# A change to a kernel

A Trainium2 kernel in raw Bass. Each change is traced through the code before it is run; then its result is given, and at the end why.

## The inputs

From the reference program:

~~~python
D_MODEL = 2048
BATCH = 1
SEQ = 256
DEPTH = 1
D_FF = 5632
A_HEADS = 8
A_HEAD_DIM = 128
Q_LORA = 512
KV_LORA = 256
IDX_HEADS = 16
IDX_DIM = 128
TOPK_MAX = 256
Q_BLOCK = 128
B_HEADS = 8
B_HEAD_DIM = 128
CONV_WIDTH = 4
CHUNK = 64
B_WIDTH = B_HEADS * B_HEAD_DIM
D_MIX = A_HEADS * A_HEAD_DIM + B_WIDTH
IN_SPLITS = (Q_LORA, KV_LORA, IDX_DIM, IDX_HEADS, B_WIDTH, B_WIDTH, B_WIDTH, B_WIDTH, B_HEADS, B_HEADS)
D_IN = sum(IN_SPLITS)
DEEPNORM_ALPHA = (2.0 * DEPTH) ** 0.25
DEEPNORM_BETA = (8.0 * DEPTH) ** -0.25
EPS = 1e-6
kernel_name = 'hybrid_dsa_gdn_macaron_block'
~~~

The reference program's inputs, by name, type and shape:

~~~text
x: float32 [1, 256, 2048]
ffn1_w_gate: float32 [1, 2048, 5632]
ffn1_w_up: float32 [1, 2048, 5632]
ffn1_w_down: float32 [1, 5632, 2048]
ln1_g: float32 [1, 2048]
ln1_b: float32 [1, 2048]
w_in: float32 [1, 2048, 5024]
q_norm_g: float32 [1, 512]
kv_norm_g: float32 [1, 256]
w_uq: float32 [1, 512, 8, 128]
w_uk: float32 [1, 8, 128, 256]
w_uv: float32 [1, 8, 256, 128]
w_q_idx: float32 [1, 512, 2048]
k_idx_ln_g: float32 [1, 128]
k_idx_ln_b: float32 [1, 128]
conv_w: float32 [1, 4, 3072]
a_log: float32 [1, 8]
dt_bias: float32 [1, 8]
o_norm_g: float32 [1, 128]
w_out: float32 [1, 2048, 2048]
ln2_g: float32 [1, 2048]
ln2_b: float32 [1, 2048]
ffn2_w_gate: float32 [1, 2048, 5632]
ffn2_w_up: float32 [1, 2048, 5632]
ffn2_w_down: float32 [1, 5632, 2048]
ln3_g: float32 [1, 2048]
ln3_b: float32 [1, 2048]
~~~

## The kernel

This version passes the check below. Parts that the changes do not touch are left out, as marked.

~~~python
from contextlib import ExitStack
import concourse.bass as bass
from concourse import mybir
ALU = mybir.AluOpType
ACT = mybir.ActivationFunctionType
F32 = mybir.dt.float32
F32R = mybir.dt.float32r
I32 = mybir.dt.int32
AX_X = mybir.AxisListType.X
P = 128
BANK = 512
EPS = 1e-6
# ... lines 13 to 18 left out
KB = 1024
# ... lines 20 to 33 left out
        self.base = []
# ... lines 35 to 75 left out
def hybrid_block(nc, x, ffn1_w_gate, ffn1_w_up, ffn1_w_down, ln1_g, ln1_b, w_in, q_norm_g, kv_norm_g,
                 w_uq, w_uk, w_uv, w_q_idx, k_idx_ln_g, k_idx_ln_b, conv_w, a_log, dt_bias, o_norm_g,
                 w_out, ln2_g, ln2_b, ffn2_w_gate, ffn2_w_up, ffn2_w_down, ln3_g, ln3_b, out):
    T = x.shape[1] // P
# ... lines 80 to 85 left out
    AH, AD = w_uq.shape[2], w_uq.shape[3]
    ID = k_idx_ln_g.shape[1]
    IH = w_q_idx.shape[2] // ID
    BH = a_log.shape[1]
    BD = o_norm_g.shape[1]
    BW = BH * BD
    TAPS = conv_w.shape[1]
    S = T * P
# ... lines 94 to 96 left out
    Z_COLS = BW + 2 * BH
    CONV_TILES = 3 * BW // P
# ... lines 99 to 124 left out
    with ExitStack() as ctx:
        base = 16512
# ... lines 127 to 129 left out
        def mz(name, kb, shape, dt=F32):
            return at(name, MZ + int(kb * KB), shape, dt)
# ... lines 132 to 140 left out
        qkvT = mz("qkvT", 0, [P, CONV_TILES, S])
        zab = mz("zab", 24, [P, T, Z_COLS])
        lat = mz("lat", 32.5, [P, T, A_COLS])
# ... lines 144 to 150 stand in the diff
        wuv = mz("wuv", 90.5, [P, AH, RT, AD])
        qidxT = mz("qidxT", 66.5, [P, IH, S])
        th = mz("th", 66.5, [P, 4, S])
# ... lines 154 to 174 left out
        vb = mz("vb", 50.5, [P, T, BH, BD])
        kbeg = mz("kbeg", 58.5, [P, T, BH, BD])
        kdec = mz("kdec", 66.5, [P, T, BH, BD])
        aiT = mz("aiT", 74.5, [P, T, BH, P])
        aT = mz("aT", 82.5, [P, T, BH, P])
        sqs = mz("sqs", 33, [P, 2, BANK])
        dT = mz("dT", 90.5, [P, T, BH, P])
        xinv = mz("xinv", 90.5, [P, T, BH, P])
        kbT = mz("kbT", 33, [P, T, BH, P])
        yinv = mz("yinv", 33, [P, T, BH, P])
# ... lines 185 to 193 stand in the diff
        ktok = at("ktok", base + 80 * KB, [P, T, BH, BD])
        cz = base + 204 * KB
        ident = at("ident", cz, [P, P])
# ... lines 197 to 217 left out
        acc0 = psum("acc0", [P, 2, BANK])
        acc1 = psum("acc1", [P, 2, BANK])
        tp = psum("tp", [P, 4, BANK])
# ... lines 221 to 227 left out
        sem = Sems()
# ... lines 229 to 233 left out
        def wait(eng, s, value):
            if not (isinstance(value, int) and value <= 0):
                eng.wait_ge(s, value)
        def load_unit(sp, p, it, u, src):
            s = ring_place(u, st.phases[p].units, RAW_SLOTS)
            free = st.freed(p, it, u, RAW_SLOTS)
            if free is not None:
                wait(sp, lo_done, free)
            sp.dma_start(raw[:, s, :, 0:src.shape[2]], src).then_inc(raw_loaded[s], 16)
# ... lines 243 to 258 left out
        def unit_mm(pe, p, it, u, acc, free, n_chunk, moving, stat, kt0, first, last, a_done=None):
# ... lines 260 to 263 left out
            for half in range(2):
# ... lines 265 to 276 left out
                else:
                    for c in range(2):
                        cols = slice((2 * half + c) * P, (2 * half + c) * P + P)
                        o = acc[:, half, c * S:c * S + S]
                        for k in range(UNIT_KT):
# ... lines 282 to 285 left out
                            pe.matmul(o, whi[:, s, k, cols], lo, start=False, stop=False,
                                      skip_group_check=True)
                            ins = pe.matmul(o, wlo[:, s, k, cols], hi, start=False, stop=end,
                                            skip_group_check=True)
# ... lines 290 to 377 left out
        def norm_quarter(dve, e, q):
            cols = slice(q * BANK, q * BANK + BANK)
# ... lines 380 to 542 left out
        def into_resid(dve, p, c, scale, in_phase):
            cols = bass.ds(c * BANK, BANK)
            for t in range(T):
# ... lines 546 to 557 left out
                dve.bn_stats(where, resid[:, t, cols]).then_inc(sem("stats"), 1)
        def ffn_dve(dve, f, last):
            def gate_up(c, prev):
# ... lines 561 to 564 left out
                for u in range(LEAD, 2 * KU + LEAD):
# ... lines 566 to 570 left out
                    if u == KU + 1:
                        dve.wait_ge(sem("tanh_gate"), c + (f * GATE_CHUNKS + 1))
                        for t in range(T):
                            dve.scalar_tensor_tensor(out=gated[:, t], in0=gated[:, t], scalar=1.0, in1=acc0[:, t],
                                                     op0=ALU.add, op1=ALU.mult).then_inc(acc0_free[t], 1)
# ... lines 576 to 590 left out
        NEG = -1e30
        SOFTMAX = [(0, slice(0, AH)), (1, slice(0, AH // 2)), (1, slice(AH // 2, AH))]
# ... lines 593 to 595 left out
        CAUSAL_FILL, TAKEN = -3e38, -3.3e38
        G8 = BH // 2
        GROUPS = [(t, hh) for t in range(T) for hh in range(2)]
# ... lines 599 to 605 stand in the diff
            return small[:, NAMES.index(name)]
        def sm_group(name, t, hh):
            return sm(name)[:, t, G8 * hh:G8 * hh + G8].unsqueeze(2).to_broadcast([P, G8, P])
        def group(tile, t, hh):
            return tile[:, t, G8 * hh:G8 * hh + G8, :]
        def bankE(i):
            return (acc0, acc0, acc1, acc1)[i][:, i % 2]
        def bankF(i):
            return tp[:, i]
        def heads4(bank):
            return bank.rearrange("p (h c) -> p h c", h=G8)
# ... lines 617 to 620 left out
        def qT_of(h, t):
            return qkvT[:, h, t * P:t * P + P]
# ... lines 623 to 639 left out
        def mixer_pool(pool):
            pool.wait_ge(unit_used, st.index(WA, 0, 0))
            for dst, src, n in ((cq_g, q_norm_g, QR), (ckv_g, kv_norm_g, KR), (ki_g, k_idx_ln_g, ID),
                                (ki_b, k_idx_ln_b, ID)):
                pool.dma_start(dst[:], src.to_broadcast([P, n])).then_inc(sem("latent_gains"), 16)
            for dst, src, n in ((alog, a_log, BH), (dtb, dt_bias, BH), (og, o_norm_g, BD)):
                pool.dma_start(dst[:], src.to_broadcast([P, n])).then_inc(sem("delta_gains"), 16)
# ... lines 647 to 650 left out
            pool.tensor_scalar(rs[:, 0], ss[:, 0], 1.0 / QR, EPS, ALU.mult, ALU.add).then_inc(sem("lat_rs"), 1)
            pool.tensor_scalar(rs[:, 1], ss[:, 1], 1.0 / KR, EPS, ALU.mult, ALU.add).then_inc(sem("lat_rs"), 1)
            pool.tensor_scalar(rs[:, 2], kmv[:, :, 1], EPS, None, ALU.add).then_inc(sem("lat_rs"), 1)
# ... lines 654 to 669 stand in the diff
            for i in range(6):
                m = 1 << i
                v = pair_mask[:, i].rearrange("p (b h j) -> p b h j", h=2, j=m)
                mark(pool.memset(v[:, :, 1, :], 1.0))
# ... lines 674 to 688 stand in the diff
                v = pair_mask[:, i].rearrange("p (b h j) -> p b (h j)", h=2, j=m)
                views.append((m, P // (2 * m), v))
                keep(v, 0, [[-2 * m, P // (2 * m)], [0, 2 * m]], 1)
            pool.wait_ge(sem("masks"), marks[0])
            for m, nb, v in views:
                keep(v, m - 1, [[2 * m, nb], [0, 2 * m]], -1)
            assert marks[0] == MASKS
# ... lines 696 to 701 left out
            pool.tensor_scalar(qk, qk, 4 * EPS, None, ALU.add).then_inc(sem("qk_r"), 1)
# ... lines 703 to 721 left out
            pool.tensor_tensor(prob0[:], prob0[:], sel[:, 0, 0:P].unsqueeze(1).to_broadcast([P, AH, P]), ALU.add)\
                .then_inc(sem("att_sel0"), 1)
            pool.wait_ge(sem("factors"), 6)
            for n, (t, hh) in enumerate(GROUPS):
                pool.wait_ge(sem("ktok"), n + 1)
                pool.tensor_tensor(group(kb, t, hh), group(ktok, t, hh), sm_group("c1", t, hh), ALU.mult)\
                    .then_inc(sem("kb"), 1)
            pool.wait_ge(sem("pinv"), 1)
            pool.tensor_tensor(prob0[:], prob0[:], pinv[:, 0].unsqueeze(2).to_broadcast([P, AH, P]), ALU.mult)\
# ... lines 731 to 740 stand in the diff
                        pool.wait_ge(sem("kk_m"), n + 1)
                    else:
                        pool.wait_ge(sem("t1_ps"), 4 * (lvl - 2) + n + 1)
                    pool.tensor_tensor(group(lev, t, hh), group(aT, t, hh),
                                       pair_mask[:, lvl].unsqueeze(1).to_broadcast([P, G8, P]), ALU.mult)\
                        .then_inc(sem("lev"), 1)
                if lvl == 1:
                    for n, (t, hh) in enumerate(GROUPS):
                        pool.wait_ge(sem("vtok"), n + 1)
                        pool.tensor_tensor(group(vb, t, hh), group(vb, t, hh), sm_group("vbs", t, hh), ALU.mult)\
# ... lines 751 to 758 stand in the diff
                pool.tensor_tensor(ro, ro, half_neg[:, 0:BH], ALU.pow).then_inc(sem("o_r"), 1)
            pool.wait_ge(sem("y_lo"), 2)
# ... lines 761 to 767 stand in the diff
                for t in range(T):
                    if t == 0:
                        act.wait_ge(acc0a_done, c + (n0[p] + 1))
# ... lines 771 to 773 left out
                    act.activation(dst[:, t, bass.ds(c * w, w)], acc0[:, t, 0:w], ACT.Copy)\
# ... lines 775 to 795 left out
            def qkv_chunk(c, prev):
# ... lines 797 to 803 left out
                for half in range(2):
# ... lines 805 to 808 left out
                    act.activation(xs[:, 2 * half:2 * half + 2, TAPS - 1:], halves(acc0[:, half]), ACT.Copy)\
                       .then_inc(acc0_free[half], 1)
# ... lines 811 to 815 left out
            def zab_chunk(c, first):
                for u in range(LEAD, KU + LEAD):
                    split_hi(act, WC, c, u)
                    if u == 2 and first:
                        act.wait_ge(sem("lat_ps"), 1)
                        act.activation(cqT[:, :, 0, :], tp_pair(0), ACT.Copy).then_inc(sem("cqT_hi"), 1)
                    if u == 3 and first:
                        act.activation(ckvT[:], halves(tp[:, 2]), ACT.Copy).then_inc(sem("latT"), 1)
                        act.activation(kidxT[:], tp[:, 3, 0:S], ACT.Copy).then_inc(sem("latT"), 1)
# ... lines 825 to 831 left out
            def square_group(g):
                act.wait_ge(sem("qk_tok"), g + 1)
                wait(act, sem("qk_ss"), g - 1)
                act.activation(sqs[:, g % 2], tp[:, 2 + g % 2], ACT.Square).then_inc(sem("qk_sq"), 1)
            for p, dst, chunks in ((WQI, qidxT, QI_CHUNKS), (WUQ, qT, UQ_CHUNKS)):
                for u in range(LEAD, chunks * QU + LEAD):
# ... lines 838 to 842 left out
                    if p == WQI and u == 6:
                        act.wait_ge(sem("gate_act"), 1)
                        act.activation(sm("spl"), sm("ax"), ACT.Ln, bias=1.0).then_inc(sem("gate_act"), 1)
                    if p == WUQ and u == 2:
                        square_group(SQ_GROUPS - 1)
                    if p == WUQ and u == 3:
                        act.wait_ge(sem("qk_r"), 1)
# ... lines 850 to 856 stand in the diff
                        j = (u - 3) // QU
                        acc, free = ((acc0, acc0_free), (acc1, acc1_free))[j % 2]
                        act.wait_ge(unit_used, st.index(p, 0, (j + 1) * QU))
                        for half in range(2):
                            act.activation(dst[:, 4 * j + 2 * half:4 * j + 2 * half + 2, :], halves(acc[:, half]),
                                           ACT.Copy).then_inc(free[half], 1)
            for i in range(SCORE_ITEMS):
# ... lines 864 to 867 left out
                act.activation(relu[:, i % 4, :, 0:n], halves(tp[:, (i + 1) % 4])[:, :, 0:n], ACT.Relu)\
                   .then_inc(sem("relu"), 1)
            for h in range(AH):
                act.wait_ge(sem("qlat_ps"), h + 1)
                act.activation(qlatT[:, :, h, :], halves(tp[:, (h + 1) % 4]), ACT.Copy).then_inc(sem("qlat"), 1)
            for n, (t, hh) in enumerate(GROUPS):
                act.wait_ge(sem("k_ps"), n + 1)
                act.activation(group(ktok, t, hh), heads4(bankE(n)), ACT.Copy).then_inc(sem("ktok"), 1)
# ... lines 876 to 890 left out
            for h in range(AH):
                act.wait_ge(sem("olat_ps"), h + 1)
                act.activation(olatT[:, :, h, :], olat_bank(h), ACT.Copy).then_inc(sem("olat"), 1)
# ... lines 894 to 896 left out
            for n, (t, hh) in enumerate(GROUPS):
                act.wait_ge(sem("v_ps"), n + 1)
                act.activation(group(vb, t, hh), heads4(bankF(n)), ACT.Copy).then_inc(sem("vtok"), 1)
                act.wait_ge(sem("dT_diff"), G8 * (n + 1))
                act.activation(group(dT, t, hh), group(dT, t, hh), ACT.Exp).then_inc(sem("dT"), 1)
            for n, (t, hh) in enumerate(GROUPS):
                act.wait_ge(sem("kbT_ps"), n + 1)
                act.activation(group(kbT, t, hh), heads4(bankE(n)), ACT.Copy).then_inc(sem("kbT"), 1)
            for s in range(STEPS + 2):
                if s < 4:
                    t, hh = GROUPS[s]
                    act.wait_ge(sem("x0_ps"), s + 1)
                    act.wait_ge(sem("qk_m"), s + 1)
                    act.activation(group(xinv, t, hh), heads4(bankE(s)), ACT.Copy).then_inc(sem("x0"), 1)
# ... lines 911 to 937 stand in the diff
                act.wait_ge(sem("yT_ps"), q + 1)
                act.activation(xT[:, AH + 4 * q:AH + 4 * q + 4, 0, :], yT_banks(q), ACT.Copy)\
# ... lines 940 to 945 left out
        def gate_exps(act):
            act.wait_ge(sem("gate_in"), 2)
            act.wait_ge(sem("delta_gains"), 48)
            act.activation(sm("ax"), sm("ax"), ACT.Exp, scale=-1.0).then_inc(sem("gate_act"), 1)
# ... lines 950 to 968 stand in the diff
        def att_bank(a):
            return halves((bankE, bankF)[a // 4](a % 4))
        def olat_bank(h):
            return halves((acc1[:, 0], acc1[:, 1], tp[:, 0])[h % 3])
        def o_bank(h):
            return (acc0[:, 0], acc0[:, 1], tp[:, 2], tp[:, 3])[h % 4][:, 0:S]
        def oT_hi(act, h):
            act.wait_ge(sem("oT_ps"), h + 1)
            act.activation(xT[:, h, 0, :], o_bank(h), ACT.Copy).then_inc(sem("oT_hi"), 1)
        def mixer_dve(dve):
# ... lines 979 to 996 left out
            def latent_norms(t):
                dve.wait_ge(sem("lat_rs"), 4)
                dve.wait_ge(sem("latent_gains"), 64)
                dve.scalar_tensor_tensor(out=lat[:, t, key], in0=lat[:, t, key], scalar=kmv[:, t, 0:1],
                                         in1=ki_g[:], op0=ALU.subtract, op1=ALU.mult).then_inc(sem("k_mid"), 1)
# ... lines 1002 to 1006 left out
                dve.scalar_tensor_tensor(out=lat[:, t, key], in0=lat[:, t, key], scalar=rs[:, 2, t:t + 1],
                                         in1=ki_b[:], op0=ALU.mult, op1=ALU.add).then_inc(sem("lat_norm"), 1)
            dve.wait_ge(sem("cw"), 2)
            def conv(c, half):
                dve.wait_ge(acc0_free[half], c + (n0[WB] + 1))
                for step in range(TAPS):
                    tap = TAPS - 1 - step
                    for j in (2 * half, 2 * half + 1):
                        dst = qkvT[:, bass.ds(4 * c + j, 1), :].rearrange("p a s -> p (a s)")
# ... lines 1016 to 1019 left out
                        else:
                            dve.wait_ge(sem("conv_sum"), c * 16 + 8 * half + 2 * (step - 1) + j % 2 + 1)
                            dve.scalar_tensor_tensor(out=dst, in0=xs[:, j, tap:tap + S], scalar=w, in1=dst,
                                                     op0=ALU.mult, op1=ALU.add).then_inc(sem("conv_sum"), 1)
# ... lines 1024 to 1059 left out
            dve.tensor_tensor(sm("xa"), zab[:, :, BW:BW + BH], dtb[:].unsqueeze(1).to_broadcast([P, T, BH]), ALU.add)\
               .then_inc(sem("gate_in"), 1)
            dve.wait_ge(sem("gate_in"), 1)
            dve.scalar_tensor_tensor(out=sm("ax"), in0=sm("xa"), scalar=-1.0, in1=sm("xa"), op0=ALU.mult,
                                     op1=ALU.max).then_inc(sem("gate_in"), 1)
# ... lines 1065 to 1069 left out
            for p, chunks in ((WQI, QI_CHUNKS), (WUQ, UQ_CHUNKS)):
                for u in range(LEAD, chunks * QU + LEAD):
# ... lines 1072 to 1076 left out
                    if p == WQI and u == 7:
                        dve.wait_ge(sem("gate_act"), 4)
                        dve.scalar_tensor_tensor(out=sm("sp"), in0=sm("xa"), scalar=0.0, in1=sm("spl"), op0=ALU.max,
                                                 op1=ALU.add).then_inc(sem("gate_mid"), 1)
                        dve.wait_ge(sem("gate_mid"), 1)
                        dve.scalar_tensor_tensor(out=sm("g"), in0=sm("sp"), scalar=-1.0,
                                                 in1=alog[:].unsqueeze(1).to_broadcast([P, T, BH]), op0=ALU.mult,
# ... lines 1084 to 1090 stand in the diff
                        dve.wait_ge(sem("gc"), 1)
                        dve.wait_ge(sem("log_k"), 1)
                        dve.scalar_tensor_tensor(out=sm("lk"), in0=sm("lk"), scalar=0.5, in1=sm("gc"), op0=ALU.mult,
                                                 op1=ALU.add).then_inc(sem("gc"), 1)
            dve.wait_ge(sem("qk_r"), 2)
            dve.wait_ge(sem("beta"), 1)
            dve.tensor_tensor(sm("c1"), sm("rk"), sm("beta"), ALU.mult).then_inc(sem("factors"), 1)
            dve.tensor_tensor(sm("c3"), sm("rk"), sm("ekd"), ALU.mult).then_inc(sem("factors"), 1)
            dve.tensor_scalar(sm("vbs"), sm("beta"), 0.5, None, ALU.mult).then_inc(sem("factors"), 1)
            dve.tensor_scalar(sm("qs"), sm("rq"), BD ** -0.5, None, ALU.mult).then_inc(sem("factors"), 1)
            dve.wait_ge(sem("factors"), 4)
            dve.tensor_tensor(sm("c2"), sm("c1"), sm("eg"), ALU.mult).then_inc(sem("factors"), 1)
# ... lines 1103 to 1107 left out
            for pair in range(SCORE_ITEMS // T):
                for hh in range(2):
                    for t in range(T):
                        i, n, h = T * pair + t, (t + 1) * P, 2 * pair + hh
                        dve.wait_ge(sem("relu"), i + 1)
                        src, dst, w = relu[:, i % 4, hh, 0:n], score[:, t, 0:n], widx[:, t, h:h + 1]
                        if h == 0:
                            dve.tensor_scalar(dst, src, w, None, ALU.mult).then_inc(sem("score_acc"), 1)
# ... lines 1116 to 1120 left out
            for r in range(KEPT // 8):
                for t in range(T):
                    n = (t + 1) * P
                    src = (work if r else score)[:, t, 0:n]
                    wait(dve, sem("taken"), T * (r - 1) + t + 1)
# ... lines 1126 to 1191 left out
            for i in (1, 2):
                heads = SOFTMAX[i][1]
                dve.wait_ge(sem("pT_ps"), RANK[i])
                dve.tensor_copy(pT0[:, heads, P:S], heads4(tp[:, 1 + i])).then_inc(sem(f"pT_part{i}"), 1)
# ... lines 1196 to 1199 left out
            dve.wait_ge(sem("gc"), 2)
            dve.wait_ge(sem("factors"), 6)
            dve.wait_ge(sem("masks"), MASKS)
            for n, (t, hh) in enumerate(GROUPS):
                dve.wait_ge(sem("gbc_ps"), n + 1)
                for k in range(G8):
                    h = G8 * hh + k
                    dve.scalar_tensor_tensor(out=dT[:, t, h], in0=bankE(n)[:, k * P:k * P + P],
                                             scalar=sm("lk")[:, t, h:h + 1], in1=not_ahead[:],
                                             op0=ALU.subtract, op1=ALU.add).then_inc(sem("dT_diff"), 1)
# ... lines 1210 to 1214 left out
            for n, (t, hh) in enumerate(GROUPS):
                times_decay("kk", aT, bankE(n), n, t, hh)
                dve.wait_ge(sem("kk_m"), n + 1)
                dve.tensor_tensor(group(yinv, t, hh), group(aT, t, hh),
                                  pair_mask[:, 0].unsqueeze(1).to_broadcast([P, G8, P]), ALU.mult)\
                   .then_inc(sem("pairs"), 1)
                dve.wait_ge(sem("pairs"), n + 1)
                dve.tensor_tensor(group(yinv, t, hh), ident[:].unsqueeze(1).to_broadcast([P, G8, P]),
                                  group(yinv, t, hh), ALU.subtract).then_inc(sem("y0"), 1)
                if n > 0:
                    times_decay("qk", aiT, bankF(n - 1), n - 1, *GROUPS[n - 1])
            for s in range(STEPS):
                t, hh = GROUPS[s % 4]
# ... lines 1228 to 1235 stand in the diff
                    if s < 12:
                        dve.wait_ge(sem("thz"), i + 1)
                        dve.scalar_tensor_tensor(out=zab[:, t, cols], in0=thz[:, t, cols], scalar=1.0,
                                                 in1=zab[:, t, cols], op0=ALU.add, op1=ALU.mult)\
                           .then_inc(sem("z"), 1)
                    else:
                        dve.wait_ge(sem("z"), i + 1)
# ... lines 1243 to 1262 stand in the diff
                dve.wait_ge(sem("o_red"), t + 1)
                dve.tensor_tensor(sm("sso")[:, t], sm("co")[:, t], sm("qs2")[:, t], ALU.mult)\
                   .then_inc(sem("o_ms"), 1)
            def y_tile(t):
                dve.wait_ge(sem("o_r"), 2 * t + 2)
                dve.wait_ge(sem("o_ms"), t + 1)
                dve.scalar_tensor_tensor(out=sm("co")[:, t], in0=sm("ro")[:, t], scalar=0.5, in1=sm("qs")[:, t],
                                         op0=ALU.mult, op1=ALU.mult).then_inc(sem("o_co"), 1)
                dve.wait_ge(sem("o_co"), t + 1)
                dve.wait_ge(sem("zo"), t + 1)
# ... lines 1273 to 1306 stand in the diff
                rows = xT[:, AH + 4 * q:AH + 4 * q + 4, :, :]
                dve.tensor_tensor(rows[:, :, 1, :], yT_banks(q), rows[:, :, 0, :].bitcast(F32), ALU.subtract)\
                   .then_inc(sem("y_lo"), 1)
# ... lines 1310 to 1319 left out
        def mixer_pe(pe):
# ... lines 1321 to 1347 left out
            def token_major(g):
                i, t, hh = SQ_ORDER[g]
                wait(pe, sem("qk_sq"), g - 1)
                for k in range(G8):
                    src = (qT_of, kT_of)[i](G8 * hh + k, t)
                    ins = pe.transpose(tp[:, 2 + g % 2, k * P:k * P + P], src, ident[:])
                ins.then_inc(sem("qk_tok"), 1)
            for p, chunks in ((WQI, QI_CHUNKS), (WUQ, UQ_CHUNKS)):
                if p == WUQ:
# ... lines 1357 to 1363 stand in the diff
                    acc, free = ((acc0, acc0_free), (acc1, acc1_free))[j % 2]
                    n = (n0, n1)[j % 2][p] + j // 2
                    for u in range(QU):
# ... lines 1367 to 1371 left out
            for i in range(SCORE_ITEMS):
                t, n = i % T, (i % T + 1) * P
                if i == 3:
                    pe.wait_ge(sem("gc"), 1)
                wait(pe, sem("relu"), i - 3)
# ... lines 1377 to 1382 left out
            for half in range(2):
                pe.wait_ge(acc0_free[half], n0[WO])
                pe.wait_ge(acc1_free[half], n1[F2GU])
# ... lines 1386 to 1412 left out
            pe.wait_ge(sem("ktok"), 4)
            keep_warm(pe, WO, acc1[:, 1], SOFTMAX_WAIT)
            for i in PART_ORDER:
                pe.wait_ge(sem("prob" if i else "prob0"), max(i, 1))
                for k, h in enumerate(range(*SOFTMAX[i][1].indices(AH))):
                    cols = slice((k % 4) * P, (k % 4) * P + P)
# ... lines 1419 to 1427 left out
            def o_head(h):
                pe.wait_ge(sem("olat"), h + 1)
                wait(pe, sem("oT_lo"), h - 3)
# ... lines 1431 to 1433 left out
            for h in range(AH):
                if h == 2:
                    pe.wait_ge(sem("pT_part2"), 2)
                wait(pe, sem("olat"), h - 2)
                bank = olat_bank(h)
# ... lines 1439 to 1476 left out
            for n, (t, hh) in enumerate(GROUPS):
                kk_mm(n, t, hh)
                if n > 0:
                    qk_mm(n - 1, *GROUPS[n - 1])
            qk_mm(3, *GROUPS[3])
            for s in range(STEPS + 2):
                if s < STEPS:
                    t, hh = GROUPS[s % 4]
                    if s < 4:
                        pe.wait_ge(sem("y0"), s + 1)
# ... lines 1487 to 1493 stand in the diff
                    else:
# ... lines 1495 to 1502 stand in the diff
                    t, hh = GROUPS[n]
# ... lines 1504 to 1574 stand in the diff
                    for t in range(T):
                        ins = pe.transpose(yT_banks(q)[:, k, t * P:t * P + P], oy[:, t, 4 * q + k], ident[:])
                ins.then_inc(sem("yT_ps"), 1)
# ... lines 1578 to 1586 left out
        def _(sp):
# ... lines 1588 to 1592 left out
            sp.dma_start(resid[:, :, 0:BANK // 2], x_v[:, :, 0:BANK // 2]).then_inc(sem("x_first"), 16)
# ... lines 1594 to 1598 left out
            for q in range(4):
                for t in range(T):
                    sp.wait_ge(sem("ln_out"), 4 * OUT_CHUNKS + T * q + t + 1)
                    cols = slice(q * BANK, q * BANK + BANK)
                    sp.dma_start(out_v[:, t, cols], resid[:, t, cols]).then_inc(sem("stored"), 16)
                    stores += 16
            sp.wait_ge(sem("stored"), stores)
        @block.gpsimd
        def _(pool):
            pool.memset(ident[:], 1.0).then_inc(sem("ident"), 1)
            pool.memset(half_neg[:], -0.5).then_inc(sem("ident"), 1)
            pool.wait_ge(sem("ident"), 2)
            pool.affine_select(out=ident[:], in_=ident[:], compare_op=ALU.is_equal, fill=0.0, base=0,
                               pattern=[[-1, P]], channel_multiplier=1).then_inc(sem("ident"), 1)
# ... lines 1613 to 1641 left out
            pe.wait_ge(sem("ident"), 3)
# ... lines 1643 to 1665 left out
~~~

## The check

Each version is built for the chip and then run in the instruction-level simulator with its race detector on. The run must end, and the outputs must be finite and agree with the reference within bounds. A version can fail by a data race, a semaphore race, a deadlock, NaN or inf, wrong values, a read of memory that it has not written, or a refusal by the build. The simulator fills memory that was never written with NaN and refuses most reads of bytes that still belong to an earlier tile.

## Change 1, to the kernel above

~~~diff
--- before.py
+++ after.py
@@ -144,7 +144,6 @@
         xs = mz("xs", 40, [P, 4, S + TAPS - 1])
         up_to = mz("up_to", 45, [P, P])
         later = mz("later", 45.5, [P, P])
-        in_half = mz("in_half", 46, [P, 2, P])
         not_ahead = mz("not_ahead", 47, [P, P])
         pair_mask = mz("pair_mask", 47.5, [P, 6, P])
         wuk = mz("wuk", 50.5, [P, AH, KR])
@@ -185,9 +184,10 @@
         kb = at("kb", base + 72 * KB, [P, T, BH, BD])
         lev = at("lev", base + 80 * KB, [P, T, BH, P])
         t1 = mz("t1", 16, [P, T, BH, P])
-        nkcdT = mz("nkcdT", 82.5, [P, T, BH, P])
+        vnew1 = mz("vnew1", 82.5, [P, BH, BD])
+        nkcdT = mz("nkcdT", 86.5, [P, BH, P])
         state = mz("state", 90.5, [P, BH, BD])
-        vnew = mz("vnew", 94.5, [P, BH, BD])
+        vnew0 = mz("vnew0", 94.5, [P, BH, BD])
         thz_sb = at("thz_sb", base + 72 * KB, [P, T, BW])
         oy = mz("oy", 8, [P, T, BH, BD])
         small = mz("small", 98.5, [P, 24, T, BH])
@@ -599,7 +599,7 @@
         SQ_ORDER = [(i, t, hh) for i in (1, 0) for t, hh in GROUPS]
         SQ_GROUPS = len(SQ_ORDER)
         LEVELS = 5
-        NAMES = ["xa", "ax", "spl", "sp", "beta", "tb", "g", "eg", "ekd", "gc", "rq", "rk", "cd0", "cd1",
+        NAMES = ["xa", "ax", "spl", "sp", "beta", "tb", "g", "eg", "ekd", "gc", "rq", "rk",
                  "c1", "c2", "c3", "vbs", "qs", "qs2", "sso", "ro", "co", "lk"]
         assert len(NAMES) <= 24
         def sm(name):
@@ -654,16 +654,12 @@
             pool.wait_ge(sem("lat_rs"), 3)
             rs_flat = rs[:].rearrange("p a t -> p (a t)")
             pool.tensor_tensor(rs_flat, rs_flat, half_neg[:, 0:3 * T], ALU.pow).then_inc(sem("lat_rs"), 1)
-            CH = P // 2
             marks = [0]
             def mark(ins):
                 ins.then_inc(sem("masks"), 1)
                 marks[0] += 1
-            def chunked(ap):
-                return ap.rearrange("p (b j) -> p b j", b=2)
             mark(pool.memset(up_to[:], 1.0))
             mark(pool.memset(later[:], 1.0))
-            mark(pool.memset(in_half[:], 1.0))
             mark(pool.memset(not_ahead[:], 0.0))
             mark(pool.memset(pair_mask[:], 0.0))
             pool.wait_ge(sem("masks"), marks[0])
@@ -674,15 +670,9 @@
             def keep(ap, base_, pattern, mult, fill=0.0):
                 mark(pool.affine_select(out=ap, in_=ap, compare_op=ALU.is_ge, fill=fill, base=base_,
                                         pattern=pattern, channel_multiplier=mult))
-            keep(chunked(up_to[:]), 0, [[CH, 2], [1, CH]], -1)
-            keep(chunked(not_ahead[:]), 0, [[CH, 2], [1, CH]], -1, NEG)
-            keep(chunked(later[:]), -1, [[-CH, 2], [-1, CH]], 1)
-            keep(in_half[:, 0], CH - 1, [[0, P]], -1)
-            keep(in_half[:, 1], -CH, [[0, P]], 1)
-            pool.wait_ge(sem("masks"), marks[0])
-            keep(chunked(up_to[:]), 0, [[-CH, 2], [0, CH]], 1)
-            keep(chunked(not_ahead[:]), 0, [[-CH, 2], [0, CH]], 1, NEG)
-            keep(chunked(later[:]), CH - 1, [[CH, 2], [0, CH]], -1)
+            keep(up_to[:], 0, [[1, P]], -1)
+            keep(not_ahead[:], 0, [[1, P]], -1, NEG)
+            keep(later[:], -1, [[-1, P]], 1)
             views = []
             for i in range(6):
                 m = 1 << i
@@ -731,10 +721,10 @@
                 .then_inc(sem("prob0"), 1)
             pool.wait_ge(sem("oT_ps"), AH)
             for n, (t, hh) in enumerate(GROUPS):
-                for dst, f in ((kbeg, "c2"), (kdec, "c3")):
-                    pool.tensor_tensor(group(dst, t, hh), group(ktok, t, hh), sm_group(f, t, hh), ALU.mult)\
-                        .then_inc(sem("k_scaled"), 1)
-            pool.wait_ge(sem("k_scaled"), 8)
+                dst, f = ((kdec, "c3"), (kbeg, "c2"))[t]
+                pool.tensor_tensor(group(dst, t, hh), group(ktok, t, hh), sm_group(f, t, hh), ALU.mult)\
+                    .then_inc(sem("k_scaled"), 1)
+            pool.wait_ge(sem("k_scaled"), 4)
             for lvl in range(1, LEVELS + 1):
                 for n, (t, hh) in enumerate(GROUPS):
                     if lvl == 1:
@@ -751,8 +741,6 @@
                             .then_inc(sem("v_scaled"), 1)
             for t in range(T):
                 ro = sm("ro")[:, t]
-                if t == T - 1:
-                    z_tile(pool, t)
                 pool.wait_ge(sem("o_ms"), t + 1)
                 pool.tensor_scalar(ro, sm("sso")[:, t], EPS, None, ALU.add).then_inc(sem("o_r"), 1)
                 pool.wait_ge(sem("o_r"), 2 * t + 1)
@@ -761,7 +749,7 @@
             pool.wait_ge(unit_used, st.index(WO, 2, 0))
             norm_gains(pool, ln2_g, ln2_b)
             norm_pool(pool, 1)
-        MASKS = 5 + 6 + 5 + 3 + 6 + 6
+        MASKS = 4 + 6 + 3 + 6 + 6
         SCORE_ITEMS = IH
         def mixer_act(act):
             def read_acc0(p, c, units, dst):
@@ -850,7 +838,7 @@
                         act.activation(sm("lk"), sm("rk"), ACT.Ln).then_inc(sem("log_k"), 1)
                     if p == WUQ and u == 4:
                         act.wait_ge(sem("cum_ps"), 1)
-                        for n, name in enumerate(("eg", "ekd", "cd0", "cd1")):
+                        for n, name in enumerate(("eg", "ekd")):
                             act.activation(sm(name).rearrange("p t h -> p (t h)"), tp[:, 0, 16 * n:16 * n + 16],
                                            ACT.Exp).then_inc(sem("decays"), 1)
                     if u % QU == 1:
@@ -911,27 +899,37 @@
                 if s < STEPS:
                     t, hh = GROUPS[s % 4]
                     act.wait_ge(sem("t1_ps"), s + 1)
-                    act.activation(group(t1, t, hh), heads4(bankF(s % 4)), ACT.Copy).then_inc(sem("t1"), 1)
-                if 0 <= s - 2 < STEPS - 4:
+                    if s < JOIN:
+                        act.activation(group(t1, t, hh), heads4(bankF(s % 4)), ACT.Copy).then_inc(sem("t1"), 1)
+                    else:
+                        act.activation(t1[LOWER, t, G8 * hh:G8 * hh + G8, 0:HALF], heads_half(bankF(s % 4), LOWER),
+                                       ACT.Copy).then_inc(sem("t1"), 1)
+                if 0 <= s - 2 < JOIN:
                     t, hh = GROUPS[(s - 2) % 4]
                     act.wait_ge(sem("x_ps"), s - 1)
-                    act.activation(group(xinv, t, hh), heads4(bankF((s - 2) % 4)), ACT.Copy).then_inc(sem("x_up"), 1)
+                    if s - 2 < JOIN - 4:
+                        act.activation(group(xinv, t, hh), heads4(bankF((s - 2) % 4)), ACT.Copy)\
+                           .then_inc(sem("x_up"), 1)
+                    else:
+                        act.activation(low(xinv, t, hh), heads_half(bankF((s - 2) % 4), UPPER), ACT.Copy)\
+                           .then_inc(sem("x_up"), 1)
                 if 4 <= s < 8:
                     t, cols = (s - 4) // 2, slice(BANK * (s % 2), BANK * (s % 2) + BANK)
                     act.activation(thz[:, t, cols], zab[:, t, cols], ACT.Tanh, scale=0.5).then_inc(sem("thz"), 1)
-            for n, (t, hh) in enumerate(GROUPS):
-                act.wait_ge(sem("kcd_ps"), n + 1)
-                act.activation(group(nkcdT, t, hh), heads4(bankF(n)), ACT.Copy, scale=-1.0)\
+            for b in range(2):
+                act.wait_ge(sem("vn_ps"), b + 1)
+                act.activation(vnew0[:, 4 * b:4 * b + 4, :], heads4(bankF(b)), ACT.Copy).then_inc(sem("vnew"), 1)
+            for b in range(2):
+                act.wait_ge(sem("kcd_ps"), b + 1)
+                act.activation(nkcdT[:, 4 * b:4 * b + 4, :], heads4(bankF(2 + b)), ACT.Copy, scale=-1.0)\
                    .then_inc(sem("nkcd"), 1)
-            for n in range(2 * T):
-                rows = slice(CHR * (n % 2), CHR * (n % 2) + CHR)
-                for b in range(2):
-                    act.wait_ge(sem("vn_ps"), 2 * n + b + 1)
-                    act.activation(vnew[rows, 4 * b:4 * b + 4, :], heads4(tp[rows, b]), ACT.Copy)\
-                       .then_inc(sem("vnew"), 1)
-                    if n % 2 == 0 and n > 0 and b == 0:
-                        square_o(act, n // 2 - 1)
-            square_o(act, T - 1)
+            act.wait_ge(sem("o_ps"), 1)
+            act.activation(t1[:, 0], o_banks(0), ACT.Square).then_inc(sem("o_sq"), 1)
+            for b in range(2):
+                act.wait_ge(sem("vn_ps"), 2 + b + 1)
+                act.activation(vnew1[:, 4 * b:4 * b + 4, :], heads4(bankE(b)), ACT.Copy).then_inc(sem("vnew"), 1)
+            act.wait_ge(sem("o_sum"), 2)
+            act.activation(t1[:, 1], oy[:, 1], ACT.Square).then_inc(sem("o_sq"), 1)
             for u in range(LEAD, 5):
                 split_hi(act, WO, 0, u)
             for q in range(2):
@@ -950,19 +948,17 @@
             act.activation(alog[:], alog[:], ACT.Exp).then_inc(sem("gate_act"), 1)
             act.activation(sm("tb"), zab[:, :, BW + BH:BW + 2 * BH], ACT.Tanh, scale=0.5)\
                .then_inc(sem("gate_act"), 1)
-        def square_o(act, t):
-            act.wait_ge(sem("o_sum"), O_SUMS[t])
-            act.activation(t1[:, t], oy[:, t], ACT.Square).then_inc(sem("o_sq"), 1)
-        def z_tile(eng, t):
-            eng.wait_ge(sem("o_sum"), O_SUMS[t])
-            eng.wait_ge(sem("z"), 8)
-            z = zab[:, t, 0:BW].rearrange("p (h d) -> p h d", d=BD)
-            eng.tensor_tensor(z, oy[:, t], z, ALU.mult).then_inc(sem("zo"), 1)
-        O_SUMS = [6, 10]
-        def state_count(n, h):
-            return h // 4 + 1 if n == 0 else 2 + BH * (n - 1) + h + 1
-        STEPS = 4 * LEVELS
-        CHR = P // 2
+        def o_banks(n):
+            banks = (acc1[:], tp[:, 0:2], tp[:, 2:4])[n]
+            return banks.rearrange("p b (h c) -> p (b h) c", h=4)
+        JOIN = 4 * LEVELS
+        STEPS = JOIN + 4
+        HALF = P // 2
+        def low(tile, t, hh):
+            return tile[0:HALF, t, G8 * hh:G8 * hh + G8, 0:HALF]
+        def heads_half(bank, rows):
+            return bank[rows, 0:G8 * HALF].rearrange("p (h c) -> p h c", h=G8)
+        UPPER, LOWER = slice(0, HALF), slice(HALF, P)
         thz = thz_sb[:]
         def yT_banks(q):
             return (acc1[:], tp[:, 0:2])[q].rearrange("p b (k s) -> p (b k) s", k=2)
@@ -1084,7 +1080,7 @@
                                                  op1=ALU.mult).then_inc(sem("g"), 1)
                         dve.tensor_scalar(sm("beta"), sm("tb"), 0.5, 0.5, ALU.mult, ALU.add).then_inc(sem("beta"), 1)
                     if p == WUQ and u == 4:
-                        dve.wait_ge(sem("decays"), 4)
+                        dve.wait_ge(sem("decays"), 2)
                         dve.tensor_copy(sm("gc").rearrange("p t h -> p (t h)"), tp[:, 0, 0:T * BH])\
                            .then_inc(sem("gc"), 1)
                     if p == WUQ and u == 5:
@@ -1228,8 +1224,12 @@
                 if s == 1:
                     times_decay("qk", aiT, bankF(3), 3, *GROUPS[3])
                 dve.wait_ge(sem("y_ps"), s + 1)
-                dve.tensor_tensor(group(yinv, t, hh), group(yinv, t, hh), heads4(bankE(s % 4)),
-                                  ALU.subtract).then_inc(sem("y_up"), 1)
+                if s < JOIN:
+                    dve.tensor_tensor(group(yinv, t, hh), group(yinv, t, hh), heads4(bankE(s % 4)),
+                                      ALU.subtract).then_inc(sem("y_up"), 1)
+                else:
+                    dve.tensor_scalar(yinv[UPPER, t, G8 * hh:G8 * hh + G8, HALF:P], heads_half(bankE(s % 4), UPPER),
+                                      -1.0, None, ALU.mult).then_inc(sem("y_up"), 1)
                 if 8 <= s < 16:
                     i = s % 4
                     t, cols = i // 2, slice(BANK * (i % 2), BANK * (i % 2) + BANK)
@@ -1243,20 +1243,6 @@
                         zt = zab[:, t, cols].rearrange("p (h d) -> p h d", d=BD)
                         dve.tensor_tensor(zt, zt, og[:].unsqueeze(1).to_broadcast([P, G8, BD]), ALU.mult)\
                            .then_inc(sem("z"), 1)
-            def o_tile(t):
-                rows = slice(CHR if t == 0 else 0, P)
-                eg = sm("eg")[rows, t]
-                for b in range(2):
-                    dve.tensor_tensor(oy[rows, t, G8 * b:G8 * b + G8], heads4(acc0[rows, b]),
-                                      eg[:, G8 * b:G8 * b + G8].unsqueeze(2).to_broadcast([P - rows.start, G8, P]),
-                                      ALU.mult).then_inc(sem("o_sum"), 1)
-                for b in range(2):
-                    dve.wait_ge(sem("o_sum"), (O_SUMS[t - 1] if t else 0) + b + 1)
-                    part = oy[rows, t, G8 * b:G8 * b + G8]
-                    dve.tensor_tensor(part, part, heads4(acc1[rows, b]), ALU.add).then_inc(sem("o_sum"), 1)
-                    if t == 0:
-                        dve.tensor_copy(oy[0:CHR, t, G8 * b:G8 * b + G8], heads4(acc1[0:CHR, b]))\
-                           .then_inc(sem("o_sum"), 1)
             def o_mean_square(t):
                 dve.wait_ge(sem("o_sq"), t + 1)
                 dve.reduce_sum(sm("co")[:, t], t1[:, t], AX_X).then_inc(sem("o_red"), 1)
@@ -1273,34 +1259,29 @@
                 dve.tensor_tensor(oy[:, t], zab[:, t, 0:BW].rearrange("p (h d) -> p h d", d=BD),
                                   sm("co")[:, t].unsqueeze(2).to_broadcast([P, BH, BD]), ALU.mult)\
                    .then_inc(sem("y"), 1)
+            def z_times_o(t):
+                z = zab[:, t, 0:BW].rearrange("p (h d) -> p h d", d=BD)
+                dve.tensor_tensor(z, o_banks(0) if t == 0 else oy[:, t], z, ALU.mult).then_inc(sem("zo"), 1)
             dve.wait_ge(sem("z"), 8)
-            for n in range(2 * T):
-                t, half = n // 2, n % 2
-                if half == 0 and t > 0:
-                    z_tile(dve, t - 1)
-                    o_mean_square(t - 1)
-                if n == 0:
-                    for b in range(2):
-                        dve.wait_ge(sem("st_ps"), b + 1)
-                        dve.tensor_copy(state[:, 4 * b:4 * b + 4], heads4(tp[:, 2 + b])).then_inc(sem("state"), 1)
-                elif n < 2 * T - 1:
-                    for h in range(BH):
-                        if h % 4 == 0:
-                            dve.wait_ge(sem("st_ps"), 2 * n + h // 4 + 1)
-                        dve.wait_ge(sem("state"), state_count(n - 1, h))
-                        dve.scalar_tensor_tensor(out=state[:, h], in0=state[:, h],
-                                                 scalar=sm(f"cd{half}")[:, t, h:h + 1],
-                                                 in1=tp[:, 2 + h // 4, (h % 4) * P:(h % 4) * P + P],
-                                                 op0=ALU.mult, op1=ALU.add).then_inc(sem("state"), 1)
-                if half == 1:
-                    if t > 0:
-                        y_tile(t - 1)
-                    dve.wait_ge(sem("o_ps"), t + 1)
-                    o_tile(t)
+            for b in range(2):
+                dve.wait_ge(sem("st_ps"), b + 1)
+                dve.tensor_copy(state[:, 4 * b:4 * b + 4], heads4(bankF(2 + b))).then_inc(sem("state"), 1)
+            dve.wait_ge(sem("o_ps"), 1)
+            z_times_o(0)
+            o_mean_square(0)
+            dve.wait_ge(sem("oq_ps"), 1)
+            dve.tensor_tensor(oy[:, 1], o_banks(1), sm("eg")[:, 1].unsqueeze(2).to_broadcast([P, BH, BD]), ALU.mult)\
+               .then_inc(sem("o_sum"), 1)
+            dve.wait_ge(sem("o_ps"), 2)
+            dve.wait_ge(sem("o_sum"), 1)
+            dve.tensor_tensor(oy[:, 1], oy[:, 1], o_banks(2), ALU.add).then_inc(sem("o_sum"), 1)
             split_lo(dve, WO, 0, 2)
-            o_mean_square(T - 1)
+            dve.wait_ge(sem("o_sum"), 2)
+            z_times_o(1)
+            o_mean_square(1)
+            y_tile(0)
             split_lo(dve, WO, 0, 3)
-            y_tile(T - 1)
+            y_tile(1)
             split_lo(dve, WO, 0, 4)
             for q in range(2):
                 dve.wait_ge(sem("y_hi"), q + 1)
@@ -1357,7 +1338,7 @@
                     pe.wait_ge(sem("g"), 1)
                     pe.wait_ge(sem("masks"), MASKS)
                     g_all = sm("g").rearrange("p t h -> p (t h)")
-                    for n, m in enumerate((up_to[:], later[:], in_half[:, 0], in_half[:, 1])):
+                    for n, m in enumerate((up_to[:], later[:])):
                         ins = pe.matmul(tp[:, 0, 16 * n:16 * n + 16], m, g_all, start=True, stop=True)
                     ins.then_inc(sem("cum_ps"), 1)
                 for j in range(chunks):
@@ -1487,7 +1468,8 @@
                         for k in range(G8):
                             ins = pe.transpose(bankE(s)[:, k * P:k * P + P], yinv[:, t, G8 * hh + k], ident[:])
                         ins.then_inc(sem("x0_ps"), 1)
-                    pe.wait_ge(sem("lev"), s + 1)
+                    if s < JOIN:
+                        pe.wait_ge(sem("lev"), s + 1)
                     if s < 4:
                         pe.wait_ge(sem("x0"), s + 1)
                         pe.wait_ge(sem("qk_m"), s + 1)
@@ -1495,8 +1477,12 @@
                         pe.wait_ge(sem("x_up"), s - 3)
                     for k in range(G8):
                         h = G8 * hh + k
-                        ins = pe.matmul(bankF(s % 4)[:, k * P:k * P + P], lev[:, t, h], xinv[:, t, h],
-                                        start=True, stop=True)
+                        if s < JOIN:
+                            ins = pe.matmul(bankF(s % 4)[:, k * P:k * P + P], lev[:, t, h], xinv[:, t, h],
+                                            start=True, stop=True)
+                        else:
+                            ins = pe.matmul(bankF(s % 4)[LOWER, k * HALF:k * HALF + HALF], aT[UPPER, t, h, LOWER],
+                                            xinv[UPPER, t, h, UPPER], start=True, stop=True)
                     ins.then_inc(sem("t1_ps"), 1)
                 if 0 <= s - 1 < STEPS:
                     n = (s - 1) % 4
@@ -1504,71 +1490,74 @@
                     pe.wait_ge(sem("t1"), s)
                     for k in range(G8):
                         h = G8 * hh + k
-                        ins = pe.matmul(bankE(n)[:, k * P:k * P + P], t1[:, t, h], yinv[:, t, h],
-                                        start=True, stop=True)
+                        if s - 1 < JOIN:
+                            ins = pe.matmul(bankE(n)[:, k * P:k * P + P], t1[:, t, h], yinv[:, t, h],
+                                            start=True, stop=True)
+                        else:
+                            ins = pe.matmul(bankE(n)[UPPER, k * HALF:k * HALF + HALF], t1[LOWER, t, h, UPPER],
+                                            yinv[LOWER, t, h, LOWER], start=True, stop=True)
                     ins.then_inc(sem("y_ps"), 1)
-                if 0 <= s - 2 < STEPS - 4:
+                if 0 <= s - 2 < JOIN:
                     n = (s - 2) % 4
                     t, hh = GROUPS[n]
                     pe.wait_ge(sem("y_up"), s - 1)
                     for k in range(G8):
-                        ins = pe.transpose(bankF(n)[:, k * P:k * P + P], yinv[:, t, G8 * hh + k], ident[:])
+                        if s - 2 < JOIN - 4:
+                            ins = pe.transpose(bankF(n)[:, k * P:k * P + P], yinv[:, t, G8 * hh + k], ident[:])
+                        else:
+                            ins = pe.transpose(bankF(n)[UPPER, k * HALF:k * HALF + HALF],
+                                               yinv[UPPER, t, G8 * hh + k, UPPER], ident[UPPER, UPPER])
                     ins.then_inc(sem("x_ps"), 1)
-            pe.wait_ge(sem("k_scaled"), 8)
-            for n, (t, hh) in enumerate(GROUPS):
-                pe.wait_ge(sem("y_up"), 4 * (LEVELS - 1) + n + 1)
-                for k in range(G8):
-                    h = G8 * hh + k
-                    ins = pe.matmul(bankF(n)[:, k * P:k * P + P], kbeg[:, t, h], yinv[:, t, h],
-                                    start=True, stop=True)
-                ins.then_inc(sem("kcd_ps"), 1)
+            def head_cols(h):
+                return slice((h % 4) * P, (h % 4) * P + P)
             pe.wait_ge(sem("v_scaled"), 4)
-            pe.wait_ge(sem("nkcd"), 4)
-            for n in range(2 * T):
-                t, half = n // 2, n % 2
-                rows = slice(CHR * half, CHR * half + CHR)
-                cols = slice(t * P + CHR * half, t * P + CHR * half + CHR)
-                def head_cols(h):
-                    return slice((h % 4) * P, (h % 4) * P + P)
-                if half == 0:
-                    wait(pe, sem("vnew"), 2 * n)
-                    for h in range(BH):
-                        ins = pe.matmul(tp[:, h // 4, head_cols(h)], yinv[:, t, h], vb[:, t, h],
-                                        start=h % 4 == 0, stop=True, skip_group_check=True)
-                        if n == 0 and h % 4 == 3:
-                            ins.then_inc(sem("vn_ps"), 1)
-                if n > 0:
-                    for h in range(BH):
-                        pe.wait_ge(sem("state"), state_count(n - 1, h))
-                        ins = pe.matmul(tp[rows, h // 4, head_cols(h)], nkcdT[:, t, h, rows], state[:, h],
-                                        start=False, stop=True, skip_group_check=True)
-                        if h % 4 == 3:
-                            ins.then_inc(sem("vn_ps"), 1)
-                    if t > 0 and half == 0:
-                        pe.wait_ge(sem("o_sum"), O_SUMS[t - 1])
-                    for h in range(BH):
-                        pe.matmul(acc0[rows, h // 4, head_cols(h)], qkvT[:, h, cols], state[:, h],
-                                  start=True, stop=True)
-                if n < 2 * T - 1:
-                    for h in range(BH):
-                        if h % 4 == 0:
-                            pe.wait_ge(sem("vnew"), 2 * n + h // 4 + 1)
-                        ins = pe.matmul(tp[:, 2 + h // 4, head_cols(h)], kdec[rows, t, h], vnew[rows, h],
-                                        start=True, stop=True)
-                        if h % 4 == 3:
-                            ins.then_inc(sem("st_ps"), 1)
-                if half == 1:
-                    pe.wait_ge(sem("vnew"), 2 * n + 2)
-                    for h in range(BH):
-                        ins = pe.matmul(acc1[:, h // 4, head_cols(h)], aiT[:, t, h], vnew[:, h],
-                                        start=True, stop=True)
-                    ins.then_inc(sem("o_ps"), 1)
+            for h in range(BH):
+                if h % 4 == 0:
+                    pe.wait_ge(sem("y_up"), JOIN + h // 4 + 1)
+                ins = pe.matmul(tp[:, h // 4, head_cols(h)], yinv[:, 0, h], vb[:, 0, h], start=True, stop=True)
+                if h % 4 == 3:
+                    ins.then_inc(sem("vn_ps"), 1)
+            pe.wait_ge(sem("k_scaled"), 4)
+            for h in range(BH):
+                if h % 4 == 0:
+                    pe.wait_ge(sem("y_up"), JOIN + 2 + h // 4 + 1)
+                ins = pe.matmul(tp[:, 2 + h // 4, head_cols(h)], kbeg[:, 1, h], yinv[:, 1, h], start=True, stop=True)
+                if h % 4 == 3:
+                    ins.then_inc(sem("kcd_ps"), 1)
+            for h in range(BH):
+                pe.matmul(acc0[:, h // 4, head_cols(h)], yinv[:, 1, h], vb[:, 1, h],
+                          start=h % 4 == 0, stop=True, skip_group_check=True)
+            for h in range(BH):
+                if h % 4 == 0:
+                    pe.wait_ge(sem("vnew"), h // 4 + 1)
+                    pe.wait_ge(sem("nkcd"), h // 4 + 1)
+                ins = pe.matmul(tp[:, 2 + h // 4, head_cols(h)], kdec[:, 0, h], vnew0[:, h], start=True, stop=True)
+                if h % 4 == 3:
+                    ins.then_inc(sem("st_ps"), 1)
+            for h in range(BH):
+                ins = pe.matmul(acc1[:, h // 4, head_cols(h)], aiT[:, 0, h], vnew0[:, h], start=True, stop=True)
+            ins.then_inc(sem("o_ps"), 1)
+            for h in range(BH):
+                if h % 4 == 0:
+                    pe.wait_ge(sem("state"), h // 4 + 1)
+                ins = pe.matmul(acc0[:, h // 4, head_cols(h)], nkcdT[:, h], state[:, h],
+                                start=False, stop=True, skip_group_check=True)
+                if h % 4 == 3:
+                    ins.then_inc(sem("vn_ps"), 1)
+            for h in range(BH):
+                ins = pe.matmul(tp[:, h // 4, head_cols(h)], qT_of(h, 1), state[:, h], start=True, stop=True)
+            ins.then_inc(sem("oq_ps"), 1)
+            for h in range(BH):
+                if h % 4 == 0:
+                    pe.wait_ge(sem("vnew"), 2 + h // 4 + 1)
+                ins = pe.matmul(tp[:, 2 + h // 4, head_cols(h)], aiT[:, 1, h], vnew1[:, h], start=True, stop=True)
+            ins.then_inc(sem("o_ps"), 1)
             def out_unit(c, u):
                 unit_mm(pe, WO, c, u, acc0, acc0_free, c + n0[WO], "w", xT, 2 * u, u == 0, u == KU - 1, acc0a_done)
-            pe.wait_ge(sem("o_sum"), O_SUMS[T - 2] + 2)
             for u in range(3):
                 out_unit(0, u)
-            pe.wait_ge(sem("o_sum"), O_SUMS[T - 1])
+            pe.wait_ge(sem("zo"), 1)
+            pe.wait_ge(sem("o_sum"), 1)
             pe.wait_ge(sem("y"), T)
             for q in range(2):
                 for k in range(4):
~~~

### Trace

1. Hunks in order.
 - 144: `in_half` removed.
 - 185: `nkcdT` shrinks to [P, BH, P] at 86.5, `vnew1` sits at 82.5, `vnew0` at 94.5.
 - 599: `cd0`, `cd1` leave `NAMES`.
 - 654/674: `up_to`, `later`, `not_ahead` become whole-tile masks with three `keep` calls. The second group and one `pool.wait_ge(sem("masks"), marks[0])` go.
 - 731/751: `k_scaled` falls from 8 to 4; Pool's `z_tile` goes.
 - 761: `MASKS` rewritten.
 - 850/1084/1357: two decays and two `cum_ps` matmuls.
 - 911/1228/1487/1504: a join level, `JOIN` 20, `STEPS` 24, on half partitions.
 - 950: helpers `o_banks`, `low`, `heads_half`.
 - 1243/1273 and the PE tail: one chunk of 128 per tile, with `vn_ps`, `kcd_ps`, `st_ps`, `o_ps`, `oq_ps`, `vnew`, `state`, `o_sum`, `zo`.

2. Masks by value. `keep(up_to[:], 0, [[1, P]], -1)` keeps j >= p, so column j sums g up to j. `later` keeps p - j - 1 >= 0. `not_ahead` fills NEG where j < p. These are the 128-wide forms. The count is 4 + 6 + 3 + 6 + 6 = 25, equal to the new `MASKS`, so the assert holds.

3. Which dependencies did the removed mask wait carry? Pool increments `masks` for four memsets and waits for 4. It then issues six `mark(pool.memset(v[:, :, 1, :], 1.0))` on `pair_mask[:, i]`, which are marks 5 to 10. Three keeps follow, marks 11 to 13, on other tiles. The views loop then issues `keep(v, 0, ...)`, an `affine_select` with `out=ap, in_=ap` on `pair_mask[:, i]`. For i=0 it reads bytes written by mark 5; for i=3, by mark 8; for i=5, by mark 10. The last Pool wait before all of these is `masks` >= 4. The old wait stood after the first five keeps and required all marks so far, the six memsets included. The next wait, before `keep(v, m - 1, ...)`, comes after the first read.

4. Could Pool's own order close it? The memset and the select cover the same partitions. The Trainium skill, "GPSIMD Engine Reference", says each Q7 core takes its own 16 partitions and starts the next instruction after its share, with stale reads measured where another core's partitions are read. Silicon danger is therefore not shown for this same-core case. The check, however, looks for accesses that nothing orders. The kernel fences Pool's own dependencies with semaphores: `pool.wait_ge(sem("ident"), 2)` before the select on `ident`, `masks` before the pair memsets, `o_r` before the pow. No semaphore orders `pair_mask` memset to select in the new text. This is a strong candidate for an unordered access, on every schedule.

5. Scaled keys. t=0 writes `kdec` with c3, t=1 writes `kbeg` with c2. PE reads only `kdec[:, 0, h]` and `kbeg[:, 1, h]` after `k_scaled` >= 4. Each read has its writer.

6. Join arithmetic. At s=20, `aT[UPPER, t, h, LOWER]` with `xinv[UPPER, ..., UPPER]` gives A21·X11 in partitions 64 to 127. ACT copies it to `t1[LOWER, ..., 0:HALF]`. The next matmul contracts partitions 64 to 127 with `yinv[LOWER, LOWER]` and writes partitions 0 to 63. DVE stores its negative in `yinv[UPPER, ..., HALF:P]`. That block was zero through the masks, so storing instead of subtracting is right. Operand pairs share start partitions 0 or 64.

7. Join counts. PE at s=20 waits `x_up` >= 17 and at s=23 waits 20. ACT produces 20 in all, the last at its s=21, fed by the transpose at PE s=21. `lev` is awaited only to 20. `y_ps` at PE s=24 needs `t1` >= 24, and ACT gives that at s=23. Before bankE(3) is rewritten at s=24, `y_up` >= 20 was met at s=21. There is no cycle and no overwrite.

8. Aliases. `nkcdT` and `vnew1` lie on `aT`. ACT writes them after `kcd_ps` and the later `vn_ps`, behind the last join matmuls, which complete in program order on PE by the Trainium skill, "TensorE: Matmul & The Clock Gate". `vnew0` and `state` lie on `xinv`, whose last reader is `t1_ps` at s=23, likewise earlier. Pool's `aT` reads precede the `lev` counts PE awaited. This closes.

9. Accumulation in `acc0`. The first set uses `start=h % 4 == 0` in each bank and the other heads find cleared bits. The `nkcdT` matmuls use `start=False` on the same columns and add. bankE(0) and bankE(1) were released by `y_up` >= 24. Sound.

10. Are the output-bank readers kept apart? After the first `o_ps`, ACT runs `act.wait_ge(sem("o_ps"), 1)` and `act.activation(t1[:, 0], o_banks(0), ACT.Square)`, reading `acc1`, both banks, all partitions. DVE runs `dve.wait_ge(sem("o_ps"), 1)` then `z_times_o(0)`, whose in0 is `o_banks(0)`, the same two banks. ACT signals `o_sq` only after its read, and DVE waits for it only inside `o_mean_square(0)`, after its own read. ACT's preceding `nkcd` work and DVE's `state` copies do not order the two: DVE's copies finish after `st_ps`, just as ACT reaches the square.

11. Does read against read matter? The Trainium skill, "PSUM — Partial Sum Buffer", says ScalarE and VectorE reads of one bank and quadrant at once raise `PSUM_COLLISION`. The kernel elsewhere orders such pairs: DVE waits for `decays` before copying from `tp[:, 0]`, and for `y_hi` before `yT_banks`. Here nothing does. This is a second unordered pair.

12. Rest of the tail. `oq_ps` overwrites tp[:, 0:2] after `vnew` >= 2. The second output product overwrites tp[:, 2:4] after `state` >= 2. `oy[:, 1]` is read by ACT after `o_sum` >= 2. `out_unit` writes `acc0` after PE has awaited `vnew` 4. The y transposes touch `acc1` after `y` >= 2. Counts are reachable.

13. The arithmetic and counts trace as sound. Two pairs lack order: the `pair_mask` memset against select on Pool, met first and on every schedule, and the ACT/DVE reads of `acc1`, a bank conflict. The forecast is a race report.

Verdict before the run: it fails with a data race (chance of passing: 8 in 100).

### Result

The version failed with a data race.

~~~text
RaceCondition: Single-core race (core 0)
READ(pair_mask_65) without proper synchronization with prior op WRITE(pair_mask_65) which is Pool instruction #29, but this READ is only synchronized with Pool instructions through #28.
Prior Instruction I-1125 :  PL Memset wait:S[s_masks]>=4 out=[dt.float32@pair_mask_65_set+1:[[768, 128], [2, 64]]] mode=Const constant=1065353216  update:S[s_masks]++1
Current Instruction I-1136 :  PL TensorScalarAffineSelect out=[dt.float32@pair_mask_65_set:[[768, 128], [1, 128]]] in=[R[Pool_zero], dt.float32@pair_mask_65_set:[[768, 128], [1, 128]]] base=0 pattern=[[-2, 64], [0, 2]] channel_multiplier=1 compare_op=AluOpType.is_ge fill_value=nan  update:S[s_masks]++1
~~~

## Trying a fix

Step 3 found it. Pool #29, I-1125, is the `pair_mask` memset on the six-memset list whose start and pattern fit `i` = 1; I-1136 is that mask's select, covered only through #28. Restore the wait before `views`. Step 10's missing order on `acc1` is mended too.

~~~diff
--- before.py
+++ after.py
@@ -674,4 +674,5 @@
             keep(not_ahead[:], 0, [[1, P]], -1, NEG)
             keep(later[:], -1, [[-1, P]], 1)
+            pool.wait_ge(sem("masks"), marks[0])
             views = []
             for i in range(6):
@@ -1268,4 +1269,5 @@
                 dve.tensor_copy(state[:, 4 * b:4 * b + 4], heads4(bankF(2 + b))).then_inc(sem("state"), 1)
             dve.wait_ge(sem("o_ps"), 1)
+            dve.wait_ge(sem("o_sq"), 1)
             z_times_o(0)
             o_mean_square(0)
~~~

At the new Pool wait `marks[0]` is 13: four memsets, six pair memsets, three keeps, all issued before it, so every select follows its memset. `MASKS` stays 25. The `o_sq` wait puts the DVE read of `acc1` after the ACT read; that square needs only `o_ps` and earlier work, so no cycle arises. The remaining risk is a further fault in the rewritten tail or join, hidden because the first race stopped the run early. Chance of passing: 77 in 100.

The patched version passed the check.

The run confirms that the patched version passes, though it was not run on a chip. No run tested either hunk alone, so the `o_sq` hunk is not proven. The first cures the unordered access. It holds the selects until the three mask keeps finish too. The second gives up the overlap of ACT's square with `z_times_o(0)`.

One index in the cause is false: `[2, 64]` with start +1 fits `m = 1 << i` at `i` = 0, not 1.

## Why change 1 failed

The rule is the checker's: an earlier write on Pool counts as finished only through a wait or an explicit drain. Before the change, the wait between the two groups of keeps required 5 + 6 + 5 = 16 and so covered all six pair memsets.

On a chip both operands start at partition 0 and span 128, so each Q7 core reads only what it wrote. The Trainium skill, "GPSIMD Engine Reference", names the hazard for partitions that a different core wrote, so likely only the checker objects; not run.

The trace in hindsight. The forecast before the first run was right. Step 3 decided it, and step 4 carried it to a report. Increments 5 to 10, keeps 11 to 13, the last wait at 4 and the total of 25 recount correctly. So do the join counts in step 7 and the release at `y_up` 24 in step 9. The message settles the question in step 4 whether Pool's queue order satisfies the checker: it does not. The second pair, in steps 10 and 11, was never reported: the one failing run stopped at `pair_mask`, and the patched version already had the `o_sq` wait. Whether the checker would object to it therefore stays open.

To carry over. When a deleted block contains a semaphore wait, list every earlier access that the wait covered, and find what now orders each one before the next conflicting access to the same bytes. Where two engines are newly released by one semaphore to read the same PSUM banks, check what separates their reads.
